# A change to a kernel

A Trainium2 kernel in Tile. Each change is traced through the code before it is run; then its result is given, and at the end why.

## The inputs

From the reference program:

~~~python
D_MODEL = 2048
BATCH = 1
SEQ = 256
DEPTH = 1
MLA_HEADS = 16
MLA_Q_RANK = 512
MLA_KV_RANK = 512
MLA_NOPE = 128
MLA_ROPE = 64
MLA_V = 128
MLA_QK_DIM = MLA_NOPE + MLA_ROPE
ROPE_THETA = 10000.0
FOX_HEADS = 16
FOX_HEAD_DIM = 128
FOX_FORGET_BIAS = 2.0
MLA_WIDTH = MLA_HEADS * MLA_V
FOX_WIDTH = FOX_HEADS * FOX_HEAD_DIM
MIX_WIDTH = MLA_WIDTH + FOX_WIDTH
Q_BLOCK = 128
PEER_HEADS = 8
PEER_QUERY_DIM = 256
PEER_HALF = PEER_QUERY_DIM // 2
PEER_N_KEYS = 128
PEER_N_EXPERTS = PEER_N_KEYS * PEER_N_KEYS
PEER_TOPK = 16
PEER_BLOCK = 128
NORM_EPS = 1e-6
IN_SPLIT_SIZES = (MLA_Q_RANK, MLA_KV_RANK, MLA_ROPE,
                  FOX_WIDTH, FOX_WIDTH, FOX_WIDTH, FOX_HEADS,
                  MLA_WIDTH, FOX_WIDTH)
IN_WIDTH = sum(IN_SPLIT_SIZES)
IN_SPLIT_POINTS = tuple(sum(IN_SPLIT_SIZES[:i + 1]) for i in range(len(IN_SPLIT_SIZES) - 1))
DEPTH_2 = 2
CHUNK = 64
LEFT_CHUNKS = 8
BAND = (LEFT_CHUNKS + 1) * CHUNK
MAX_REL = 128
N_MEM = 256
MIX_WIDTH_2 = D_MODEL
def setup_inputs(seed=0):
    out = dict(first_inputs(seed))
    for name, value in second_inputs(seed + 1).items():
        if name != "x":
            out[name + "_2"] = value
    return out
def setup_inputs(seed=0):
    import zlib
    import numpy as np
    out = dict(_drawn_inputs(seed))
    spreads = {}
    factors = {'mix_norm_g': 3.499,
     'b_gate': 6.941,
     'mla_q_latent_g': 7.222,
     'mla_kv_latent_g': 6.316,
     'mla_q_norm_g': 7.723,
     'mla_k_norm_g': 7.638,
     'fox_q_norm_g': 5.064,
     'fox_k_norm_g': 5.705,
     'mem_2': 7.218,
     'a_rel_bias_2': 8.0,
     'b_gate_w_2': 3.529,
     'b_gate_b_2': 8.0,
     'b_norm_g_2': 8.0,
     'w_mem_kv_2': 6.137}
    for name, (base, spread) in spreads.items():
        noise = np.random.default_rng([zlib.crc32(name.encode()), seed]).standard_normal(out[name].shape)
        drawn = base * np.exp(spread * noise) if base else spread * noise
        out[name] = __import__('jax').numpy.asarray(drawn.astype(out[name].dtype))
    for name, factor in factors.items():
        out[name] = (out[name] * factor).astype(out[name].dtype)
    return out
~~~

## The kernel

This version passes the check below. Parts that the changes do not touch are left out, as marked.

~~~python
import numpy as np
import concourse.bacc as _bacc
import concourse.bass as bass
import concourse.tile as tile
from concourse import bass_utils, mybir
from concourse._compat import with_exitstack
F = mybir.dt.float32
R = mybir.dt.float32r
B16 = mybir.dt.bfloat16
I32 = mybir.dt.int32
U32 = mybir.dt.uint32
AF = mybir.ActivationFunctionType
OP = mybir.AluOpType
AX = mybir.AxisListType
P = 128
D = 2048
KT = 16
NEG = -1.0e30
EPS = 1e-6
# ... lines 20 to 26 stand in the diff
AHEAD = 2
@with_exitstack
def tile_kernel(ctx, tc, a, o):
    nc = tc.nc
    ctx.enter_context(tc.manual_schedule())
    ar = ctx.enter_context(tc.tile_pool(name="ar", bufs=1))
    cp = ctx.enter_context(tc.tile_pool(name="cp", bufs=1))
    wp = ctx.enter_context(tc.tile_pool(name="wp", bufs=SPLIT_BUFS))
    dp = ctx.enter_context(tc.tile_pool(name="dp", bufs=1, space=bass.MemoryType.DRAM))
    ps = ctx.enter_context(tc.tile_pool(name="ps", bufs=2, space=bass.MemoryType.PSUM))
    V, S, G, PE = nc.vector, nc.scalar, nc.gpsimd, nc.tensor
    uid = [0]
    def new(shape, dt=F, cls=None):
        n = 4 if dt != B16 else 2
        for s in shape[1:]:
            n *= s
        if cls is None:
            cls = next(c for c in SIZES if SIZES[c] >= n)
        uid[0] += 1
        return ar.tile(list(shape), dt, tag=cls, bufs=SLOTS[cls], name=f"{cls}_{uid[0]}")
    def const(shape, name, dt=F):
        return cp.tile(list(shape), dt, tag=name, name=name)
    def psum(tag, shape=(P, 512), dt=F):
        uid[0] += 1
        return ps.tile(list(shape), dt, tag=tag, bufs=4 if tag == "acc" else 2, name=f"{tag}_{uid[0]}")
    def row(ap, n, off=0, parts=P):
        return bass.AP(tensor=ap.tensor, offset=off, ap=[[0, parts], [1, n]])
    def load(dst, src):
        nc.sync.dma_start(dst, src)
    tasks = []
    class Task:
# ... lines 58 to 65 left out
        def finish(self):
            while not self.done:
                self.step()
    def spawn(gen):
        t = Task(gen)
        tasks.append(t)
        return t
# ... lines 73 to 77 left out
    def later(n, fn):
        def gen():
            for _ in range(n):
                yield
            fn()
        return spawn(gen())
# ... lines 84 to 87 left out
    def load_raw(i):
        if i < len(srcs):
            ap, kt, n = srcs[i]
            t = wp.tile([P, kt, n], F, tag="raw", bufs=RAW_BUFS, name=f"raw{i}")
            load(t, ap)
            raws[i] = t
    def split(i):
        if i < len(srcs):
            _, kt, n = srcs[i]
            r = raws.pop(i)
            hi = wp.tile([P, kt, n], R, tag="whi", bufs=SPLIT_BUFS, name=f"whi{i}")
            lo = wp.tile([P, kt, n], R, tag="wlo", bufs=SPLIT_BUFS, name=f"wlo{i}")
            S.copy(hi, r)
            V.tensor_sub(lo, r, hi.bitcast(F))
            splits[i] = (hi, lo)
    def nxt():
        i = pos[0]
        pos[0] += 1
        split(i + AHEAD)
        load_raw(i + AHEAD + RAW_BUFS)
        return splits.pop(i)
    def job(src_list, fn):
# ... lines 110 to 124 stand in the diff
            tick()
    def mm3(out, xh, xl, wh, wl, first, last):
        PE.matmul(out, xh, wh, start=first, stop=False)
        PE.matmul(out, xh, wl, start=False, stop=False)
        PE.matmul(out, xl, wh, start=False, stop=last)
    def sel(x, k):
        return x[k // 4][:, k % 4] if isinstance(x, list) else x[:, k]
    def chunk(src_list, xs, after, before=None, n=512):
        def fn():
            if before:
                before()
            xh, xl = xs()
            acc = [psum("acc") for _ in range(2)]
            k0, np_ = 0, len(src_list)
            for pi in range(np_):
                kt = src_list[pi][1]
                hi, lo = nxt()
# ... lines 142 to 151 left out
    def pieces(ap, n=512):
        return [(ap[i], 4, n) for i in range(ap.shape[0])]
    ident = const([P, P], "ident")
# ... lines 155 to 157 left out
    def rstd(ss, n, inv, eps, scale=None):
        r = new([P, n])
        G.tensor_scalar(r, ss, inv, eps, op0=OP.mult, op1=OP.add)
        G.tensor_tensor(r, r, nhalf[:, :n], op=OP.pow)
        return r
    def transposes(ins, evac):
        for b0 in range(0, len(ins), 2):
            nb = min(2, len(ins) - b0)
            pt = psum("bt", (P, 2, 256))
            for b in range(nb):
                for tt in range(2):
                    PE.transpose(pt[:, b, tt * P:(tt + 1) * P], ins[b0 + b][tt], ident)
            evac(b0, nb, pt[:, :nb])
    def evac_split(hi, lo, gain=None):
        def f(b0, nb, pt):
            if gain is None:
                S.copy(hi[:, b0:b0 + nb], pt)
                V.tensor_sub(lo[:, b0:b0 + nb], pt, hi[:, b0:b0 + nb].bitcast(F))
            else:
                for b in range(nb):
                    g = gain[:, b0 + b:b0 + b + 1]
                    S.activation(hi[:, b0 + b], pt[:, b], AF.Copy, scale=g)
                    V.scalar_tensor_tensor(lo[:, b0 + b], pt[:, b], g, hi[:, b0 + b].bitcast(F),
                                           op0=OP.mult, op1=OP.subtract)
        return f
    def square_sums(dst, src, scale):
        junk = new([P, src.shape[2]], cls="b512" if src.shape[2] <= 128 else "k2")
        for j in range(src.shape[1]):
            S.activation(junk, src[:, j], AF.Square, scale=scale, accum_out=dst[:, j:j + 1])
# ... lines 187 to 193 left out
        V.tensor_tensor(t, t, x, op=OP.min)
        S.activation(t, t, AF.Exp)
        V.tensor_scalar(u, t, 1.0, None, op0=OP.add)
# ... lines 197 to 202 left out
        V.tensor_scalar(x, x, 0.0, None, op0=OP.min)
        V.tensor_sub(x, x, t)
    def causal_heads(parts, extra, bias, vt, y):
        prob, probT, rs = {}, {}, {}
        def scores(h):
            pp = parts(h)
            sc = psum("bs", (P, 3, P))
# ... lines 210 to 232 left out
        def trans(h):
            pr = prob.pop(h)
            pt = psum("bt", (P, 3, P))
# ... lines 236 to 240 left out
        def values(h):
            t, r = probT.pop(h), rs.pop(h)
            py = psum("bs", (P, 2, P))
            PE.matmul(py[:, 0], t[:, 0], vt[:, 0, h], start=True, stop=True)
            PE.matmul(py[:, 1], t[:, 1], vt[:, 0, h], start=True, stop=False)
            PE.matmul(py[:, 1], t[:, 2], vt[:, 1, h], start=False, stop=True)
            for tt in range(2):
                S.activation(y[:, tt, h], py[:, tt], AF.Copy, scale=r[:, tt:tt + 1])
        for s in range(6):
            if s >= 2:
                values(s - 2)
            if 1 <= s <= 4:
                trans(s - 1)
            if s < 4:
                scores(s)
# ... lines 256 to 277 stand in the diff
            load(xt[:, tt], a["x"][:, tt])
        part = new([P, 2, 4])
        for tt in range(2):
            square_sums(part[:, tt], heads4(xt[:, tt]), 1.0)
        V.tensor_reduce(ss, part, axis=AX.X, op=OP.add)
        rx = const([P, 2], "rx")
        r = rstd(ss, 2, 1.0 / D, EPS)
        G.tensor_copy(rx, r)
        st["rx"] = rx
# ... lines 287 to 289 left out
        gk = const([P, 8], "g_heads")
# ... lines 291 to 305 left out
    def rope_tables():
# ... lines 307 to 312 left out
        for tt in range(2):
# ... lines 314 to 316 left out
        V.tensor_scalar(k, k, magic, None, op0=OP.subtract)
# ... lines 318 to 325 left out
        S.activation(t, ang, AF.Sin, scale=0.5)
        V.tensor_mul(cs, t, t)
        V.tensor_scalar(cs, cs, -2.0, 1.0, op0=OP.mult, op1=OP.add)
        for nm, scale in (("q", 192.0 ** -0.5), ("k", 1.0)):
            g = new([P, 64])
            load(g, row(a["g_rope_" + nm], 64))
            tb = const([P, 2, 4, 32], "rope_" + nm)
# ... lines 333 to 336 left out
            st["rope_" + nm] = tb
    def rope(dst, src, tb, tt, nh):
        def t(i):
            return tb[:, tt, i].unsqueeze(1).to_broadcast([P, nh, 32])
        x1, x2, o1, o2 = src[:, :, 0:32], src[:, :, 32:64], dst[:, :, 0:32], dst[:, :, 32:64]
        t1 = new([P, nh, 32])
        t2 = new([P, nh, 32])
        G.tensor_tensor(t1, x1, t(0), op=OP.mult)
        G.tensor_tensor(t2, x2, t(1), op=OP.mult)
        G.tensor_tensor(o1, t1, t2, op=OP.subtract)
        t1 = new([P, nh, 32])
        t2 = new([P, nh, 32])
        G.tensor_tensor(t1, x1, t(2), op=OP.mult)
        G.tensor_tensor(t2, x2, t(3), op=OP.mult)
# ... lines 351 to 374 stand in the diff
        ssk = const([P, 2], "kpe_ss")
        lf = new([P, 2, 16])
        bf = new([P, 16])
        load(bf, row(a["b_forget"], 16))
        for tt in range(2):
            r = st["rx"][:, tt:tt + 1]
            V.tensor_scalar(kp[:, tt, 0], acc[tt][:, 0:64], r, None, op0=OP.mult)
            V.scalar_tensor_tensor(lf[:, tt], acc[tt][:, 64:80], r, bf, op0=OP.mult, op1=OP.add)
        cum = const([16, 256], "cum")
        st["kr"], st["ssk"], st["cum"] = kr, ssk, cum
        def gen():
            for tt in range(2):
                square_sums(ssk[:, tt:tt + 1], kp[:, tt], 1.0)
                rope(kr[:, tt], kp[:, tt], st["rope_k"], tt, 1)
            log_sigmoid(lf.rearrange("p a b -> p (a b)"), 32)
            yield
            yield
            pc = psum("bs", (16, 2, P))
            PE.matmul(pc[:, 0], lf[:, 0], st["tri"], start=True, stop=True)
            PE.matmul(pc[:, 1], lf[:, 0], st["ones"], start=True, stop=False)
            PE.matmul(pc[:, 1], lf[:, 1], st["tri"], start=False, stop=True)
            S.activation(cum, pc.rearrange("p a b -> p (a b)"), AF.Copy, scale=-1.0)
        spawn(gen())
# ... lines 398 to 400 left out
    def norm_heads(acc, ss0, inv, key, gain, extra_scale=None, rope_src=None):
        outT = new([P, 4, 256])
        st[key] = outT
# ... lines 404 to 407 left out
        def gen():
            ss = new([P, 8])
# ... lines 410 to 422 left out
            tok = new([P, 2, 4, P])
# ... lines 424 to 449 left out
    def fox(g):
# ... lines 451 to 454 left out
        def v_after(acc):
# ... lines 456 to 458 left out
            def gen():
                qT, kT = st.pop("fqT" + str(g)), st.pop("fkT" + str(g))
                for t in (st["fq_task"], st["fk_task"]):
                    while not t.done:
                        yield
                y = new([P, 2, 4, P])
                def extra(h, out, diag, n):
                    PE.matmul(out, ident[:16, 4 * g + h:4 * g + h + 1].to_broadcast([16, P]), st["cum"][:, :n], start=False, stop=False)
                    PE.matmul(diag, identb, maskb, start=False, stop=True)
                yield from causal_heads(lambda h: [(qT[:, h], kT[:, h])], extra, None, vt, y)
                store_y(4 + g, y)
# ... lines 470 to 474 left out
            return spawn(wait())
        return q_after, k_after, v_after
    def q_rope_after(j):
        def after(acc):
            raw = new([P, 2, 8, 64])
# ... lines 480 to 484 left out
            def gen():
                for tt in range(2):
                    t = new([P, 8, 64])
                    G.tensor_tensor(t, raw[:, tt], raw[:, tt], op=OP.mult)
                    V.tensor_reduce(sq[:, tt], t, axis=AX.X, op=OP.add)
                    rope(rot[:, tt], raw[:, tt], st["rope_q"], tt, 8)
                yield
            spawn(gen())
        return after
    def mla(g):
# ... lines 495 to 503 left out
        def v_after(acc):
# ... lines 505 to 509 left out
            def gen():
                while not (tq.done and tk.done):
                    yield
                y = new([P, 2, 4, P])
                def parts(h):
                    pr = slice(64 * (h % 2), 64 * (h % 2) + 64)
                    return [(qT[:, h], kT[:, h]), (qr[pr, h // 2], kr[pr, h // 2])]
                def extra(h, out, diag, n):
                    PE.matmul(diag, identb, maskb, start=False, stop=True)
                yield from causal_heads(parts, extra, None, vt, y)
                store_y(g, y)
            st["att", g] = spawn(gen())
        return q_after, k_after, v_after
    jobs.append(start)
    xs = lambda: st["x"]
# ... lines 525 to 535 stand in the diff
        if g % 2 == 0:
            chunk(pieces(a["wq_up"][g // 2:g // 2 + 1]), cq, q_rope_after(g // 2))
        chunk(pieces(a["wq_up"][2 + g:3 + g]), cq, q)
        chunk(pieces(a["wkv_up"][g:g + 1]), ckv, k)
        chunk(pieces(a["wkv_up"][4 + g:5 + g]), ckv, v)
# ... lines 541 to 545 left out
    def gate(c):
        def before():
            bg = new([P, 512])
            load(bg, row(a["b_gate"], 512, off=512 * c))
            y = new([P, 2, 512])
            load(y, yd[c])
            st["gin", c] = (bg, y)
        def after(acc):
            bg, y = st.pop(("gin", c))
            hi, lo = new([P, 4, 256], R), new([P, 4, 256], R)
            st["mT", c] = (hi, lo)
            z = new([P, 2, 512])
            for tt in range(2):
                V.scalar_tensor_tensor(z[:, tt], acc[tt], st["rx"][:, tt:tt + 1], bg, op0=OP.mult, op1=OP.add)
            def gen():
                S.activation(z, z, AF.Sigmoid)
                G.tensor_tensor(z, z, y, op=OP.mult)
                yield
                yield
# ... lines 565 to 571 stand in the diff
                if kg == 0 and n == 0:
                    xa = new([P, 2, D], cls="k16")
                    load(xa, a["x"])
                    st["xa"] = xa
                acc = [psum("acc") for _ in range(2)]
                for j in range(2):
                    c = 2 * kg + j
                    st["mT_task", c].finish()
                    mh, ml = st["mT", c]
                    hi, lo = nxt()
                    for k in range(4):
                        for tt in range(2):
                            tk = slice(tt * P, tt * P + P)
                            mm3(acc[tt], mh[:, k, tk], ml[:, k, tk], hi[:, k], lo[:, k],
                                j == 0 and k == 0, j == 1 and k == 3)
                    if j == 1:
                        xa = st["xa"]
                        for tt in range(2):
                            xc = xa[:, tt, n * 512:(n + 1) * 512]
                            V.tensor_tensor(xc, acc[tt], xc, op=OP.add)
                        if kg == 3:
                            x_ready(n)
                    tick()
            job([(a["w_out"][2 * kg + j, n], 4, 512) for j in range(2)], fn)
# ... lines 596 to 612 stand in the diff
                r = rstd(ss, 2, 1.0 / D, EPS)
                rh = const([P, 2], "rh")
                G.tensor_copy(rh, r)
                st["rh"] = rh
                load(xd, xa)
            yield
        st["xr", n] = spawn(gen())
# ... lines 620 to 629 left out
    gd = dp.tile([8, P, P, 32], F, name="gd")
    ad = dp.tile([32, P, 1024], F, name="ad")
    xd = dp.tile([P, 2, D], F, name="xd")
    slot = {}
    def peer_start():
# ... lines 635 to 637 left out
        io = const([P, P], "iota")
# ... lines 639 to 644 left out
    def peer_q(c):
        def after(acc):
            tok = new([P, 2, 512])
# ... lines 648 to 650 left out
            def gen():
# ... lines 652 to 656 left out
                for tt in range(2):
# ... lines 658 to 661 left out
                    sc = new([P, 4, P])
# ... lines 663 to 681 left out
    def route():
# ... lines 683 to 685 left out
        sT = {}
        for nm in ("i1", "i2"):
            sT[nm] = new([P, 256])
        ghT, glT = new([P, 256], R), new([P, 256], R)
        for tt in range(2):
# ... lines 691 to 698 left out
            hi, lo = new([P, 8, 16]), new([P, 8, 16])
# ... lines 700 to 704 left out
            for which, sel, nm in ((0, hi, "i1"), (1, lo, "i2")):
                for h0 in range(0, 8, 2):
# ... lines 707 to 711 left out
                    V.tensor_reduce(slot[nm][:, tt, 16 * h0:16 * h0 + 32].rearrange("p (h k) -> p h k", h=2), eq,
                                    axis=AX.X, op=OP.add)
                    yield
            nm8, sm = new([P, 8]), new([P, 8])
            V.tensor_scalar(nm8, ts[:, :, 0], -1.0, None, op0=OP.mult)
            V.tensor_tensor(ts, ts, nm8.unsqueeze(2).to_broadcast([P, 8, 16]), op=OP.add)
            S.activation(ts, ts, AF.Exp)
            V.tensor_reduce(sm, ts, axis=AX.X, op=OP.add)
            V.reciprocal(sm, sm)
            V.tensor_tensor(slot["gt"][:, tt].rearrange("p (h k) -> p h k", h=8), ts,
                            sm.unsqueeze(2).to_broadcast([P, 8, 16]), op=OP.mult)
            yield
            pt = psum("bt", (P, 3, P))
            for i, nm in enumerate(("i1", "i2", "gt")):
                PE.transpose(pt[:, i], slot[nm][:, tt], ident)
            tk = slice(tt * P, tt * P + P)
            V.tensor_copy(sT["i1"][:, tk], pt[:, 0])
            V.tensor_copy(sT["i2"][:, tk], pt[:, 1])
            S.copy(ghT[:, tk], pt[:, 2])
            V.tensor_sub(glT[:, tk], pt[:, 2], ghT[:, tk].bitcast(F))
# ... lines 732 to 757 stand in the diff
            for tt in range(2):
                V.tensor_scalar(tok[:, tt], acc[tt], st["rh"][:, tt:tt + 1], None, op0=OP.mult)
            aT = new([P, 4, 256])
            def gen():
                yield
                transposes([[tok[:, tt, b * P:(b + 1) * P] for tt in range(2)] for b in range(4)],
                           lambda b0, nb, pt: S.activation(aT[:, b0:b0 + nb], pt, AF.Gelu))
                yield
# ... lines 766 to 772 stand in the diff
        load(gt.rearrange("p b i t -> p b (i t)"),
             gd[:, :, 4 * c:4 * c + 4].rearrange("b p i t -> p b (i t)"))
        st["vin", c] = (at, gt)
    def gate_mul(c):
        at, gt = st.pop(("vin", c))
        hi, lo = new([P, 4, 256], R), new([P, 4, 256], R)
        V.tensor_tensor(at.rearrange("p i (b t) -> p i b t", b=8), at.rearrange("p i (b t) -> p i b t", b=8),
                        gt.rearrange("p b i t -> p i b t"), op=OP.mult)
        S.copy(hi, at)
        V.tensor_sub(lo, at, hi.bitcast(F))
        st["w", c] = (hi, lo)
    def expert_v(c0, last):
# ... lines 785 to 799 stand in the diff
                if n in (2, 3) and not last:
                    gate_mul(c0 + n)
                acc = [psum("acc") for _ in range(2)]
                for j in range(2):
                    wh, wl = st["w", c0 + j]
                    hi, lo = nxt()
                    for k in range(4):
                        for tt in range(2):
                            tk = slice(tt * P, tt * P + P)
                            mm3(acc[tt], wh[:, k, tk], wl[:, k, tk], hi[:, k], lo[:, k],
                                j == 0 and k == 0, j == 1 and k == 3)
                    if j == 1:
                        xa = st["xa"]
                        for tt in range(2):
                            xc = xa[:, tt, n * 512:(n + 1) * 512]
                            V.tensor_tensor(xc, acc[tt], xc, op=OP.add)
                        if last:
                            mem_tile(n)
                            x2_ready(n)
                            if n == 3:
                                load(xd, xa)
                    tick()
            job([(a["peer_v"][c0 + j, n], 4, 512) for j in range(2)], fn)
    def mem_tile(j):
        if j == 0:
            st["mem"] = ([], [])
        raw = new([P, 4, 256])
# ... lines 827 to 842 stand in the diff
        def after(acc):
# ... lines 844 to 854 stand in the diff
                           lambda b0, nb, pt: V.tensor_copy(outT[:, b0:b0 + nb], pt))
            st[key + "_task"] = spawn(gen())
        return after
    def to_tokens(key):
        def after(acc):
            vt = new([P, 2, 4, P])
            st[key] = vt
            for tt in range(2):
                S.copy(vt[:, tt].rearrange("p h d -> p (h d)"), acc[tt])
        return after
    def mem_kv(l):
        chunk(pieces(a["w_mem_kv"][l, 0]), lambda: st["mem"], to_heads("memk", 1.0))
        chunk(pieces(a["w_mem_kv"][l, 1]), lambda: st["mem"], to_tokens("memv"))
    def gate_logits(l):
# ... lines 869 to 875 stand in the diff
            load(gw, a["gate_w"][l])
            load(gb, row(a["gate_b"], 256, off=256 * l))
            def gen():
                yield
                pt = psum("bt", (16, 2, P))
                for tt in range(2):
                    PE.transpose(pt[:, tt], tok[:, tt], ident)
                lrT = new([16, 2, P])
                V.tensor_copy(lrT, pt)
                yield
                pl = psum("bs", (P, 2, 256))
                for tt in range(2):
                    PE.matmul(pl[:, tt], lrT[:, tt], gw, start=True, stop=True)
                V.tensor_tensor(lg, pl, gb.unsqueeze(1).to_broadcast([P, 2, 256]), op=OP.add)
                f = lg.rearrange("p a b -> p (a b)")
                log_sigmoid(f, 512)
                V.tensor_scalar(f, f, 1.0 / 16, None, op0=OP.mult)
            st["lg_task"] = spawn(gen())
        return after
    def gla(l):
# ... lines 896 to 899 left out
        def gen():
# ... lines 901 to 910 left out
            ss = new([P, 2, 4])
# ... lines 912 to 960 left out
    def band(l, g):
# ... lines 962 to 965 left out
        def gen():
            while not (tq.done and tk.done):
                yield
            bs = new([P, 4, 2, P])
            load(bs, a["a_bias"][l, :, 4 * g:4 * g + 4])
            yield from causal_heads(lambda h: [(qT[:, h], kT[:, h])], None, lambda h: bs[:, h], vt, y)
        st["y_task", g] = spawn(gen())
    def memory(l):
# ... lines 974 to 977 left out
        def gen():
# ... lines 979 to 981 left out
            for s in range(6):
# ... lines 983 to 991 left out
                if 1 <= s <= 4:
                    h = s - 1
                    pr, r = pend.pop(("p", h))
                    pt = psum("bt", (P, 4, P))
# ... lines 996 to 1000 left out
                if s < 4:
                    h = s
                    sc = psum("bs", (P, 2, 256))
# ... lines 1004 to 1014 left out
    def z_gate(i):
        def after(acc):
            st["y_task", i].finish()
            y = st["y", i]
            z = new([P, 2, 512])
            if i == 0:
                st["yT"] = ([], [])
            hi, lo = new([P, 4, 256], R), new([P, 4, 256], R)
            st["yT"][0].append(hi)
            st["yT"][1].append(lo)
            for tt in range(2):
                S.activation(z[:, tt], acc[tt], AF.Silu)
            G.tensor_tensor(z, z, y.rearrange("p a h d -> p a (h d)"), op=OP.mult)
            def gen():
                yield
                transposes([[z[:, tt, b * P:(b + 1) * P] for tt in range(2)] for b in range(4)], evac_split(hi, lo))
# ... lines 1031 to 1068 stand in the diff
                    if n == 0:
                        st["yT_task", pi].finish()
                    hi, lo = nxt()
                    for k in range(4):
                        for tt in range(2):
                            tk = slice(tt * P, tt * P + P)
                            mm3(acc[tt], yh[pi][:, k, tk], yl[pi][:, k, tk], hi[:, k], lo[:, k],
                                pi == 0 and k == 0, pi == 3 and k == 3)
                    if pi == 3:
                        xa = st["xa"]
                        for tt in range(2):
                            xc = xa[:, tt, n * 512:(n + 1) * 512]
                            V.scalar_tensor_tensor(xc, xc, ALPHA, acc[tt], op0=OP.mult, op1=OP.add)
# ... lines 1082 to 1094 stand in the diff
        def av_after(g):
            def f(acc):
                to_tokens("av")(acc)
                band(l, g)
            return f
        def mq_after(acc):
            to_heads("mq", 128.0 ** -0.5)(acc)
            memory(l)
        def reload():
            st["xa"] = new([P, 2, D], cls="k16")
            load(st["xa"], xd)
# ... lines 1106 to 1121 stand in the diff
    jobs.append(lambda: st.__setitem__("route", spawn(route())))
    for c in range(32):
        expert_u(c)
    for c0 in range(0, 32, 2):
        expert_v(c0, c0 == 30)
    for l in range(2):
        layer(l)
    run()
def prep(inp):
    f = lambda n: np.asarray(inp[n])
    d = {}
    x = f("x")[0]
    ca = np.ascontiguousarray
    d["xT"] = ca(x.T.reshape(16, 128, 256).transpose(1, 0, 2))
    d["x"] = ca(x.reshape(2, 128, 2048).transpose(1, 0, 2))
    d["positions"] = ca(f("positions")[0].reshape(2, 128).T)
    def tiles(w):
        k, n = w.shape
# ... lines 1140 to 1153 stand in the diff
    d["wkv_up"] = tiles(np.concatenate([w[:, :, :128].reshape(512, 2048), w[:, :, 128:].reshape(512, 2048)], 1))[:, 0]
    d["w_out"] = ca(tiles(f("w_out")[0]).transpose(1, 0, 2, 3, 4))
    d["g_mix"] = ca(f("mix_norm_g")[0].reshape(16, 128).T)
    d["g_ffn"] = ca(f("ffn_norm_g")[0].reshape(16, 128).T)
    d["g_lat"] = ca(np.concatenate([f("mla_q_latent_g")[0].reshape(4, 128), f("mla_kv_latent_g")[0].reshape(4, 128)]).T)
    gq, gk = f("mla_q_norm_g")[0], f("mla_k_norm_g")[0]
    fq, fk = f("fox_q_norm_g")[0], f("fox_k_norm_g")[0]
    d["g_heads"] = ca(np.stack([gq[:128], gk[:128], fq, fk, fq, fk, fq, fk], 1))
    d["g_rope_q"], d["g_rope_k"] = ca(gq[128:]), ca(gk[128:])
    d["b_forget"], d["b_gate"] = ca(f("b_forget")[0]), ca(f("b_gate")[0])
    d["w_peer_q"] = tiles(f("w_peer_q")[0])
    d["sub_keys"] = ca(f("peer_sub_keys")[0].reshape(16, 128, 128).transpose(2, 0, 1))
    d["peer_u"] = ca(f("peer_u")[0].reshape(128, 32, 4, 4, 4, 128).transpose(1, 3, 5, 4, 2, 0)).reshape(32, 4, 128, 4, 512)
    d["peer_v"] = ca(f("peer_v")[0].reshape(128, 32, 4, 4, 512).transpose(1, 3, 0, 2, 4))
# ... lines 1168 to 1177 stand in the diff
    d["ln_g"], d["ln_b"] = ca(f("ln_g_2")), ca(f("ln_b_2"))
    ii = np.arange(128)
    dist = ii[:, None] - ii[None, :]
    far = f("a_rel_bias_2")[:, :, np.clip(dist + 128, -128, 128) + 128]
    near = np.where(ii[None, :] // 64 > ii[:, None] // 64, np.float32(NEG), f("a_rel_bias_2")[:, :, dist + 128])
    d["a_bias"] = ca(np.stack([far, near], 3).transpose(0, 2, 1, 3, 4))
    lev = np.zeros((128, 8, 128), np.float32)
    msk = np.zeros((128, 8, 128), np.float32)
    for s, h in enumerate((64, 32, 16, 8, 4, 2, 1)):
        edge = (ii // (2 * h)) * 2 * h + h - 1
        t, u = ii[:, None], ii[None, :]
        lev[:, s] = np.where(u > edge, (t > edge) & (t <= u), (t > u) & (t <= edge))
# ... lines 1190 to 1212 left out
~~~

## The check

Each version is built for the chip and then run in the instruction-level simulator with its race detector on. The run must end, and the outputs must be finite and agree with the reference within bounds. A version can fail by a data race, a semaphore race, a deadlock, NaN or inf, wrong values, a read of memory that it has not written, or a refusal by the build. The simulator fills memory that was never written with NaN and refuses most reads of bytes that still belong to an earlier tile. Tile gives a tile its slot at its first write; tiles of one tag take their slots in the order in which the code first writes them, while other ready work may be reordered; a deadlock over slots is found when the kernel is built.

## Change 1, to the kernel above

~~~diff
--- before.py
+++ after.py
@@ -20,7 +20,7 @@
 LN_EPS = 1e-5
 ALPHA = 4.0 ** 0.25
 PI = 3.141592653589793
-SLOTS = {"b64": 24, "b512": 6, "k1": 12, "k2": 10, "k4": 11, "k16": 3}
+SLOTS = {"b64": 24, "b512": 6, "k1": 12, "k2": 10, "k4": 19, "k16": 1}
 SIZES = {"b64": 64, "b512": 512, "k1": 1024, "k2": 2048, "k4": 4096, "k16": 16384}
 RAW_BUFS = 3
 SPLIT_BUFS = 3
@@ -110,15 +110,6 @@
         srcs.extend(src_list)
         jobs.append(fn)
     def run():
-        for i in range(AHEAD):
-            load_raw(i)
-        for i in range(AHEAD, AHEAD + RAW_BUFS):
-            pass
-        for i in range(AHEAD):
-            split(i)
-            load_raw(AHEAD + i)
-        for i in range(2 * AHEAD, AHEAD + RAW_BUFS):
-            load_raw(i)
         for fn in jobs:
             fn()
         while tasks:
@@ -256,22 +247,28 @@
             yield
     st = {}
     def start():
-        c = a["c_ident"]
-        load(ident, c)
+        gm = const([P, KT], "g_mix")
+        load(gm, a["g_mix"])
+        st["x"] = ([], [])
+        for i in range(4):
+            xr = new([P, 4, 256])
+            load(xr, a["xT"][:, 4 * i:4 * i + 4])
+            if i < AHEAD + RAW_BUFS:
+                load_raw(i)
+            xh, xl = new([P, 4, 256], R), new([P, 4, 256], R)
+            for j in range(4):
+                g = gm[:, 4 * i + j:4 * i + j + 1]
+                S.activation(xh[:, j], xr[:, j], AF.Copy, scale=g)
+                V.scalar_tensor_tensor(xl[:, j], xr[:, j], g, xh[:, j].bitcast(F), op0=OP.mult, op1=OP.subtract)
+            st["x"][0].append(xh)
+            st["x"][1].append(xl)
+            if i < AHEAD:
+                split(i)
+        load_raw(4)
+    def start2():
+        load(ident, a["c_ident"])
         V.memset(nhalf, -0.5)
         V.tensor_copy(identb, ident)
-        gm = const([P, KT], "g_mix")
-        load(gm, a["g_mix"])
-        xr = new([P, KT, 256], cls="k16")
-        xh, xl = new([P, KT, 256], R), new([P, KT, 256], R)
-        for k in range(0, KT, 4):
-            load(xr[:, k:k + 4], a["xT"][:, k:k + 4])
-            for j in range(k, k + 4):
-                g = gm[:, j:j + 1]
-                S.activation(xh[:, j], xr[:, j], AF.Copy, scale=g)
-                V.scalar_tensor_tensor(xl[:, j], xr[:, j], g, xh[:, j].bitcast(F), op0=OP.mult, op1=OP.subtract)
-        st["x"] = (xh, xl)
-    def start2():
         xt = new([P, 2, D], cls="k16")
         ss = new([P, 2])
         for tt in range(2):
@@ -351,24 +348,34 @@
         G.tensor_tensor(o2, t1, t2, op=OP.add)
     def latent(which):
         def after(acc):
-            ss = new([P, 2])
+            ss, part = new([P, 2]), new([P, 2, 2])
             hi, lo = new([P, 4, 256], R), new([P, 4, 256], R)
             st[which] = (hi, lo)
+            halves = [t if isinstance(t, tuple) else (t[:, 0:256], t[:, 256:512]) for t in acc]
             def gen():
                 for tt in range(2):
-                    square_sums(ss[:, tt:tt + 1], acc[tt].unsqueeze(1), st["rx"][:, tt:tt + 1])
+                    for i, t in enumerate(halves[tt]):
+                        square_sums(part[:, tt, i:i + 1], t.unsqueeze(1), st["rx"][:, tt:tt + 1])
+                V.tensor_reduce(ss, part, axis=AX.X, op=OP.add)
                 r = rstd(ss, 2, 1.0 / 512, EPS)
                 G.tensor_mul(r, r, st["rx"])
                 yield
                 tok = new([P, 2, 512])
                 for tt in range(2):
-                    V.tensor_scalar(tok[:, tt], acc[tt], r[:, tt:tt + 1], None, op0=OP.mult)
+                    n = 0
+                    for t in halves[tt]:
+                        w = t.shape[1]
+                        V.tensor_scalar(tok[:, tt, n:n + w], t, r[:, tt:tt + 1], None, op0=OP.mult)
+                        n += w
                 yield
                 g = st["g_lat"][:, 0:4] if which == "cq" else st["g_lat"][:, 4:8]
                 transposes([[tok[:, tt, b * P:(b + 1) * P] for tt in range(2)] for b in range(4)],
                            evac_split(hi, lo, g))
             st[which + "_task"] = spawn(gen())
         return after
+    def kv_after(acc):
+        kpe_after([t[:, 216:296] for t in acc])
+        latent("ckv")([(half["a"][tt][:, 0:296], acc[tt][:, 0:216]) for tt in range(2)])
     def kpe_after(acc):
         kp = const([P, 2, 1, 64], "kpe")
         kr = const([P, 2, 1, 64], "kpe_rot")
@@ -525,11 +532,12 @@
     w1 = a["w1"]
     chunk(pieces(w1[0]), xs, latent("cq"))
     jobs.insert(1, start2)
-    chunk(pieces(w1[1]), xs, latent("ckv"), before=rope_tables)
-    chunk([(a["w1s"], KT, 80)], xs, kpe_after, n=80)
+    half = {}
+    chunk(pieces(a["w1s"][0], 296), xs, lambda acc: half.update(a=acc), before=rope_tables, n=296)
+    chunk(pieces(a["w1s"][1], 296), xs, kv_after, n=296)
     def fox_jobs(g):
         for j, f in enumerate(fox(g)):
-            chunk(pieces(w1[2 + 3 * g + j]), xs, f)
+            chunk(pieces(w1[1 + 3 * g + j]), xs, f)
     def mla_jobs(g):
         q, k, v = mla(g)
         cq, ckv = lambda: st["cq"], lambda: st["ckv"]
@@ -565,7 +573,7 @@
                 transposes([[z[:, tt, b * P:(b + 1) * P] for tt in range(2)] for b in range(4)],
                            evac_split(hi, lo))
             st["mT_task", c] = spawn(gen())
-        chunk(pieces(w1[14 + c]), xs, after, before=before)
+        chunk(pieces(w1[13 + c]), xs, after, before=before)
     def wout(kg):
         for n in range(4):
             def fn(n=n):
@@ -596,17 +604,19 @@
     def x_ready(n):
         if n == 0:
             st["x_ss"] = new([P, 2, 4])
-            st["h2"] = (new([P, KT, 256], R), new([P, KT, 256], R))
+            st["h2"] = ([], [])
             gf = const([P, KT], "g_ffn")
             load(gf, a["g_ffn"])
             st["g_ffn"] = gf
-        xa, (hi, lo) = st["xa"], st["h2"]
+        xa, hi, lo = st["xa"], new([P, 4, 256], R), new([P, 4, 256], R)
+        st["h2"][0].append(hi)
+        st["h2"][1].append(lo)
         def gen():
             junk = new([P, 512])
             for tt in range(2):
                 S.activation(junk, xa[:, tt, n * 512:(n + 1) * 512], AF.Square, accum_out=st["x_ss"][:, tt, n:n + 1])
             transposes([[xa[:, tt, (4 * n + b) * P:(4 * n + b + 1) * P] for tt in range(2)] for b in range(4)],
-                       evac_split(hi[:, 4 * n:4 * n + 4], lo[:, 4 * n:4 * n + 4], st["g_ffn"][:, 4 * n:4 * n + 4]))
+                       evac_split(hi, lo, st["g_ffn"][:, 4 * n:4 * n + 4]))
             if n == 3:
                 ss = new([P, 2])
                 V.tensor_reduce(ss, st["x_ss"], axis=AX.X, op=OP.add)
@@ -732,26 +742,30 @@
             yield
             for tb in range(4 * tt, 4 * tt + 4):
                 stage = new([P, P, 32])
-                for t0 in range(32 * tb, 32 * tb + 32, 4):
-                    pg = psum("bs", (P, 4, P))
-                    ohs = []
-                    for t in range(t0, t0 + 4):
-                        oh, rh, rl = (new([P, P], R) for _ in range(3))
+                ohs = None
+                for t0 in list(range(32 * tb, 32 * tb + 32, 4)) + [None]:
+                    prev, ohs = ohs, None
+                    if t0 is not None:
+                        ohs = (t0, *(new([P, 4, P], R) for _ in range(3)))
                         io = st["iota"]
-                        G.tensor_scalar(oh, io, sT["i1"][:, t:t + 1], None, op0=OP.is_equal)
-                        V.tensor_scalar(rh, io, sT["i2"][:, t:t + 1], ghT[:, t:t + 1].bitcast(F),
-                                        op0=OP.is_equal, op1=OP.mult)
-                        V.tensor_scalar(rl, io, sT["i2"][:, t:t + 1], glT[:, t:t + 1].bitcast(F),
-                                        op0=OP.is_equal, op1=OP.mult)
-                        ohs.append((oh, rh, rl))
-                    for j, (oh, rh, rl) in enumerate(ohs):
-                        PE.matmul(pg[:, j], oh, rh, start=True, stop=False)
-                        PE.matmul(pg[:, j], oh, rl, start=False, stop=True)
-                    q = t0 - 32 * tb
-                    S.copy(stage[:, :, q:q + 4], pg.rearrange("p j i -> p i j"))
-                    yield
-                yield
-                load(gd[tb], stage)
+                        for j in range(4):
+                            t = t0 + j
+                            G.tensor_scalar(ohs[1][:, j], io, sT["i1"][:, t:t + 1], None, op0=OP.is_equal)
+                            for dst, g in ((ohs[2], ghT), (ohs[3], glT)):
+                                V.tensor_scalar(dst[:, j], io, sT["i2"][:, t:t + 1], g[:, t:t + 1].bitcast(F),
+                                                op0=OP.is_equal, op1=OP.mult)
+                    if prev is not None:
+                        p0, oh, rh, rl = prev
+                        pg = psum("bs", (P, 4, P))
+                        for j in range(4):
+                            PE.matmul(pg[:, j], oh[:, j], rh[:, j], start=True, stop=False)
+                            PE.matmul(pg[:, j], oh[:, j], rl[:, j], start=False, stop=True)
+                        q = p0 - 32 * tb
+                        S.copy(stage[:, :, q:q + 4], pg.rearrange("p j i -> p i j"))
+                    if t0 is not None:
+                        yield
+                later(0, lambda tb=tb, stage=stage: load(gd[tb], stage))
+                yield
     def expert_u(c):
         def after(acc):
             tok = new([P, 2, 512])
@@ -766,7 +780,14 @@
                 yield
                 load(ad[c], aT.rearrange("p a b -> p (a b)"))
             st["u", c] = spawn(gen())
-        chunk(pieces(a["peer_u"][c]), lambda: st["h2"], after)
+        def before():
+            if c == 30:
+                st["route"].finish()
+                later(2, lambda: (gate_in(0), gate_in(1)))
+            if c == 31:
+                gate_mul(0)
+                gate_mul(1)
+        chunk(pieces(a["peer_u"][c]), lambda: st["h2"], after, before=before)
     def gate_in(c):
         at, gt = new([P, 4, 256]), new([P, 8, 4, 32])
         load(at.rearrange("p a b -> p (a b)"), ad[c])
@@ -785,15 +806,8 @@
         for n in range(4):
             def fn(n=n):
                 if n == 0 and c0 == 0:
-                    st["route"].finish()
                     st["xa"] = new([P, 2, D], cls="k16")
                     load(st["xa"], xd)
-                    for c in range(32):
-                        st["u", c].finish()
-                    for c in range(2):
-                        gate_in(c)
-                    for c in range(2):
-                        gate_mul(c)
                 if n == 0 and not last:
                     gate_in(c0 + 2)
                     gate_in(c0 + 3)
@@ -827,16 +841,18 @@
         load(raw, a["memT"][:, 4 * j:4 * j + 4])
         hi, lo = new([P, 4, 256], R), new([P, 4, 256], R)
         S.copy(hi, raw)
-        V.tensor_sub(lo, raw, hi.bitcast(F))
+        G.tensor_tensor(lo, raw, hi.bitcast(F), op=OP.subtract)
         st["mem"][0].append(hi)
         st["mem"][1].append(lo)
     def x2_ready(n, plain=True):
         if n == 0:
-            st["x2"] = (new([P, KT, 256], R), new([P, KT, 256], R))
-        xa, (hi, lo) = st["xa"], st["x2"]
+            st["x2"] = ([], [])
+        xa, hi, lo = st["xa"], new([P, 4, 256], R), new([P, 4, 256], R)
+        st["x2"][0].append(hi)
+        st["x2"][1].append(lo)
         def gen():
             transposes([[xa[:, tt, (4 * n + b) * P:(4 * n + b + 1) * P] for tt in range(2)] for b in range(4)],
-                       evac_split(hi[:, 4 * n:4 * n + 4], lo[:, 4 * n:4 * n + 4]))
+                       evac_split(hi, lo))
             yield
         return spawn(gen())
     def to_heads(key, scale):
@@ -844,11 +860,8 @@
             tok = new([P, 2, 512])
             outT = new([P, 4, 256])
             st[key] = outT
-            ab = scale if isinstance(scale, tuple) else (scale,)
-            w = 512 // len(ab)
-            for tt in range(2):
-                for i, sc in enumerate(ab):
-                    S.activation(tok[:, tt, i * w:i * w + w], acc[tt][:, i * w:i * w + w], AF.Copy, scale=sc)
+            for tt in range(2):
+                S.activation(tok[:, tt], acc[tt], AF.Copy, scale=scale)
             def gen():
                 yield
                 transposes([[tok[:, tt, b * P:(b + 1) * P] for tt in range(2)] for b in range(4)],
@@ -869,7 +882,7 @@
         def after(acc):
             tok = new([P, 2, 16])
             for tt in range(2):
-                S.copy(tok[:, tt], acc[tt][:, 0:16])
+                S.copy(tok[:, tt], acc[tt])
             lg = new([P, 2, 256])
             st["lg"] = lg
             gw, gb = new([16, 256]), new([P, 256])
@@ -1031,38 +1044,40 @@
             st["yT_task", i] = spawn(gen())
         return after
     def out2(l):
-        def normed():
+        def rows(n):
+            gb = new([P, 2, 512])
+            load(gb[:, 0], row(a["ln_g"], 512, off=D * l + 512 * n))
+            load(gb[:, 1], row(a["ln_b"], 512, off=D * l + 512 * n))
+            st["gb", n] = gb
+        def gen():
             xa, mv = st["xa"], st["stats"]
-            for n in range(4):
-                gb = new([P, 2, 512])
-                load(gb[:, 0], row(a["ln_g"], 512, off=D * l + 512 * n))
-                load(gb[:, 1], row(a["ln_b"], 512, off=D * l + 512 * n))
-                st["gb", n] = gb
-            ag = new([P, 2, 2])
+            ag, nb = new([P, 2, 2]), new([P, 2])
             for tt in range(2):
                 V.bn_aggr(ag[:, tt], mv[:, tt])
             r = rstd(ag[:, :, 1], 2, 1.0, LN_EPS)
+            V.scalar_tensor_tensor(nb, ag[:, :, 0], -1.0, r, op0=OP.mult, op1=OP.mult)
             for n in range(4):
                 gb = st.pop(("gb", n))
                 for tt in range(2):
                     xc = xa[:, tt, n * 512:(n + 1) * 512]
-                    V.tensor_scalar(xc, xc, ag[:, tt, 0:1], r[:, tt:tt + 1], op0=OP.subtract, op1=OP.mult)
+                    S.activation(xc, xc, AF.Identity, scale=r[:, tt:tt + 1], bias=nb[:, tt:tt + 1])
                     V.tensor_tensor(xc, xc, gb[:, 0], op=OP.mult)
                     V.tensor_tensor(xc, xc, gb[:, 1], op=OP.add)
                     if l == 1:
                         load(o[:, tt, n * 512:(n + 1) * 512], xc)
-        def gen():
-            normed()
+                if l == 0:
+                    yield
+                    x2_ready(n)
             if l == 0:
                 yield
-                for n in range(4):
-                    x2_ready(n)
-                    yield
-                load(xd, st["xa"])
+                load(xd, xa)
         for n in range(4):
             def fn(n=n):
                 if n == 0:
                     st["stats"] = new([P, 2, 4, 6])
+                if n == 2:
+                    for i in range(4):
+                        rows(i)
                 yh, yl = st["yT"]
                 acc = [psum("acc") for _ in range(2)]
                 for pi in range(4):
@@ -1082,13 +1097,28 @@
                             V.bn_stats(st["stats"][:, tt, n], xc)
                         if n == 3:
                             st["ln_task"] = spawn(gen())
-                    if n == 3 and l == 0:
+                    if n == 1 and l == 0:
                         mem_tile(pi)
                     tick()
             job(pieces(a["w_out_2"][l, n]), fn)
     def layer(l):
         w = a["w2"][l]
         xs2 = lambda: st["x2"]
+        def bq_after(acc):
+            gate_logits(l)([t[:, 256:272] for t in acc])
+            st["bqk"] = new([P, 4, 256])
+            to_pairs(acc, 0, 0.125)
+        def bk_after(acc):
+            to_pairs(acc, 2, 1.0)
+        def to_pairs(acc, b, scale):
+            tok, outT = new([P, 2, 256]), st["bqk"]
+            for tt in range(2):
+                S.activation(tok[:, tt], acc[tt][:, 0:256], AF.Copy, scale=scale)
+            def gen():
+                yield
+                transposes([[tok[:, tt, i * P:(i + 1) * P] for tt in range(2)] for i in range(2)],
+                           lambda b0, nb, pt: V.tensor_copy(outT[:, b + b0:b + b0 + nb], pt))
+            st["bqk_task"] = spawn(gen())
         def bv_after(acc):
             to_tokens("bv")(acc)
             gla(l)
@@ -1106,16 +1136,16 @@
         mem_kv(l)
         if l == 1:
             jobs.append(lambda: st["ln_task"].finish())
-        chunk(pieces(w[0]), xs2, to_heads("bqk", (0.125, 1.0)))
-        chunk([(a["w2s"][l], KT, 16)], xs2, gate_logits(l), n=16)
-        chunk(pieces(w[1]), xs2, bv_after)
+        chunk(pieces(a["w2q"][l], 272), xs2, bq_after, n=272)
+        chunk(pieces(a["w2k"][l], 256), xs2, bk_after, n=256)
+        chunk(pieces(w[0]), xs2, bv_after)
         for g in range(2):
-            chunk(pieces(w[2 + 3 * g]), xs2, to_heads("aq", 128.0 ** -0.5))
-            chunk(pieces(w[3 + 3 * g]), xs2, to_heads("ak", 1.0))
-            chunk(pieces(w[4 + 3 * g]), xs2, av_after(g))
-        chunk(pieces(w[8]), xs2, mq_after)
+            chunk(pieces(w[1 + 3 * g]), xs2, to_heads("aq", 128.0 ** -0.5))
+            chunk(pieces(w[2 + 3 * g]), xs2, to_heads("ak", 1.0))
+            chunk(pieces(w[3 + 3 * g]), xs2, av_after(g))
+        chunk(pieces(w[7]), xs2, mq_after)
         for i in range(4):
-            chunk(pieces(w[9 + i]), xs2, z_gate(i), before=reload if i == 3 else None)
+            chunk(pieces(w[8 + i]), xs2, z_gate(i), before=reload if i == 3 else None)
         out2(l)
     for c in range(4):
         peer_q(c)
@@ -1140,14 +1170,14 @@
         return ca(w.reshape(k // 512, 4, 128, n // 512, 512).transpose(3, 0, 2, 1, 4))
     w = f("w_in")[0]
     o = np.cumsum([0, 512, 512, 64, 2048, 2048, 2048, 16, 2048, 2048])
-    cols = [np.arange(0, 1024)]
+    cols = [np.arange(0, 512)]
     for g in range(4):
         for j in range(3):
             cols.append(np.arange(o[3 + j] + 512 * g, o[3 + j] + 512 * g + 512))
     cols.append(np.arange(o[7], o[9]))
     d["w1"] = tiles(w[:, np.concatenate(cols)])
-    sm = np.concatenate([np.arange(o[2], o[3]), np.arange(o[6], o[7])])
-    d["w1s"] = ca(w[:, sm].reshape(16, 128, 80).transpose(1, 0, 2))
+    sm = np.concatenate([np.arange(o[1], o[3]), np.arange(o[6], o[7])])
+    d["w1s"] = ca(w[:, sm].reshape(4, 4, 128, 2, 296).transpose(3, 0, 2, 1, 4))
     w = f("w_q_up")[0].reshape(512, 16, 192)
     d["wq_up"] = tiles(np.concatenate([w[:, :, 128:].reshape(512, 1024), w[:, :, :128].reshape(512, 2048)], 1))[:, 0]
     w = f("w_kv_up")[0].reshape(512, 16, 256)
@@ -1168,10 +1198,12 @@
     d["memT"] = ca(f("mem_2")[0].T.reshape(16, 128, 256).transpose(1, 0, 2))
     q = np.cumsum([0, 1024, 1024, 1024, 1024, 256, 256, 512, 512, 16, 512, 512])
     r = lambda i, j=0: np.arange(q[i] + 512 * j, q[i] + 512 * j + 512)
-    cols = np.concatenate([r(4), r(6), r(0), r(1), r(2), r(0, 1), r(1, 1), r(2, 1), r(9), r(3), r(3, 1), r(7), r(10)])
+    cols = np.concatenate([r(6), r(0), r(1), r(2), r(0, 1), r(1, 1), r(2, 1), r(9), r(3), r(3, 1), r(7), r(10)])
     w = f("w_in_2")
     d["w2"] = np.stack([tiles(w[l][:, cols]) for l in range(2)])
-    d["w2s"] = ca(w[:, :, q[8]:q[9]].reshape(2, 16, 128, 16).transpose(0, 2, 1, 3))
+    half = lambda m: ca(m.reshape(2, 4, 4, 128, -1).transpose(0, 1, 3, 2, 4))
+    d["w2q"] = half(np.concatenate([w[:, :, q[4]:q[5]], w[:, :, q[8]:q[9]]], 2))
+    d["w2k"] = half(w[:, :, q[5]:q[6]])
     d["w_mem_kv"] = np.stack([tiles(m) for m in f("w_mem_kv_2")])
     d["w_out_2"] = np.stack([tiles(m) for m in f("w_out_2")])
     d["gate_w"], d["gate_b"], d["b_norm_g"] = ca(f("b_gate_w_2")), ca(f("b_gate_b_2")), ca(f("b_norm_g_2"))
~~~

### Trace

1. Hunks in order.
- `SLOTS`: k4 11→19, k16 3→1.
- `run`: weight prologue removed; `start` gains it, and x becomes 4+4 k4 tiles. The ident load, the `nhalf` memset and the `identb` copy move to `start2`.
- `latent`: two partial sums of squares; `kv_after` joins two PSUM halves.
- Jobs: `w1s` is two 296-wide halves; `w1` indices drop by one.
- `x_ready`, `x2_ready`: lists of k4 tiles.
- `route`: one-hots become [P,4,P] (k2), software-pipelined; the gd store goes through `later(0, …)`.
- `expert_u`: `before` at c=30 and 31 takes over the first `gate_in`/`gate_mul`.
- `mem_tile`: subtract moves to G. `to_heads` loses its tuple scale.
- `out2`: early `rows`, LN on S, mem tiles at n=1.
- `layer` and `prep`: `w2q`, `w2k`, shifted `w2`.

2. Space. k4 adds 8·4096 = 32768 bytes; k16 drops 2·16384 = 32768. The sum is unchanged. The raw, whi and wlo tags keep their [P,4,512] maximum of 8192 bytes, since 4·296·4 = 4736.

3. Does the prologue still feed `nxt`? In `start`: load_raw 0, split 0, load 1, split 1, load 2, load 3, load 4. Raws 2, 3, 4 fill the three slots, and raw 3 and 4 reuse slots whose splits are already emitted. The first `nxt` does split(2), load_raw(5), so no index is skipped. `start` runs inside `run`, after all `srcs.extend`. `ident`, `nhalf` and `identb` are written in `start2`, job 1, before the first chunk; `start` uses none of them.

4. Weight columns. o[1]=512, o[3]=1088, o[6]=7232, o[7]=7248, so `sm` has 576+16 = 592 = 2·296 columns. Half 1 begins at latent column 296: 216 latent columns, then 64 kpe, then 16 forget. `t[:, 216:296]` and the 296+216 split agree. `part[:, tt, i:i+1]` is filled for both tt and i before the reduce. The second table has q[4]=4096, q[5]=4352, q[6]=4608, q[8]=5632, q[9]=5648: w2q is 256+16 = 272, w2k is 256. Removing `r(4)` shifts every w2 index by one, and the uses 0, 1–6, 7, 8–11 match. For w1, 1+3g+j and 13+c match too.

5. Can the two-chunk hold of "acc" deadlock? The tag has four slots. cq takes 0,1; half a takes 2,3; half b takes 0,1; the following chunk needs two of the four tiles of half a and half b read first. Those reads are `latent` gen step 1 (S squares) and step 2 (V `tensor_scalar`). The chunk's tick lines are left out. With the printed form of `wout`, where the completion work precedes `tick()`, step 1 is emitted at half b's last tick and step 2 after the next chunk's piece m. Before step 2, V only has split(m+2), whose wlo slot comes from piece m-1, already complete on PE. So V reaches the read and PE resumes. Were the tick before `after`, step 2 would stand behind split(m+3), which needs piece m: a cycle. The printed lines do not show that form, so this remains a residual risk.

6. k4 in the x phase: x holds 8, leaving 11, the old count. In the x2 phase 8 are likewise held, leaving 11. At the last expert_v, before n=3, there are w 4 + mem 6 + x2 6 + raw 1 = 17; at n=3 the w tiles' last matmuls precede `mem_tile(3)`. It fits.

7. k4 in `out2(0)`: yT 8 + mem 8 + gb 4 = 20 against 19. Does gb 3 block the sync queue for ever? Let m be n=2, pi=0. `rows` precedes nxt(m), but raw m+4 was loaded at nxt(m-1). gb 3 holds back load_raw(m+5), so S and V stop at split(m+5), emitted at nxt(m+3). Split(m+4), emitted at nxt(m+2), is already past. PE runs m to m+3, then m+4, which is n=3, pi=0; its acc slots are those of n=1, whose V reads were emitted before m. Piece m+4 is the last reader of yT[0], which frees two slots, and gb 3 loads. The shortage resolves itself, even with one more tile held.

8. k16 with one slot. The order is xt, `wout` xa, eight `stage` tiles, `expert_v` xa, and in each of the two layers `ws` of `gla` and then the reload. Each predecessor's readers are emitted before the next first write, provided `stage` is checked. At tick t the last copy occurs and `later(0)` is spawned. At t+1 route only builds one-hots, because `prev` is None, and the store is emitted. At t+2 the next stage is first written. The store is ahead.

9. That fails if `st["route"].finish()` must run several tb at once, since the store tasks would not be stepped. Route yields: each tb gives 8+1 = 9, four give 36, plus 8 for the `top16` loop over h, 8 for the index loop and two others, 54 per tt and 108 for both, some hidden, beside the first waits for the `pq` tasks. Ticks over c=0..29 at four each are 120. Route should end before c=30.

10. Is gd complete before `gate_in(0)`? A pending `later(0)` store is emitted on its first step, while `later(2)` acts on its third. `gate_in` thus comes at c=30's third tick, before c=31's `gate_mul`. `ad` and `gd` are DRAM tiles, so the writes are tracked. k4 at c=31: h2 8 + vin 4 + w 4 + tok 1 = 17. The removed `st["u", c].finish()` calls leave u31 to ticks during expert_v(0), long before gate_in(31) at c0=28.

11. Route one-hots: 3 k2 tiles per group with two groups alive is 6 of 10. `pg` is 2 KiB, one bank; each j group opens and closes before the next. The Trainium skill's PSUM page says a first_mm clears bits and not data, so earlier finished columns survive.

12. `bqk`: q writes blocks 0,1 and k writes 2,3. `bqk_task` is overwritten by k's task, but q's has had four more ticks. `gate_logits` receives a 16-wide slice per tt.

13. LN: nb = -mean·r, and Identity(r·x+nb) equals the old expression. Scale and bias are [P,1] operands, the per-partition pointer form the Trainium skill's ScalarE page describes. x2_ready(3) is spawned on about the fifth step, with nine ticks available (one plus eight in mem_kv), so the transposes precede w2q. G's subtract in `mem_tile` has SBUF operands only, and the GPSIMD page's ban on PSUM is not met.

14. Weighing: no certain fault. The riskiest new access is the deferred read of the two halves while the next chunk claims two of their slots, closed by V having only split(m+2) ahead under a tick after `after`. The 20-against-19 k4 count is closed by `yh[0]`'s last matmul at n=3. The forecast is a pass, with a slot deadlock as the main alternative.

Verdict before the run: it passes the check (chance of passing: 73 in 100).

### Result

The version passed the check.

## Why change 1 passed

A near version deadlocked:

~~~text
DeadlockException: Deadlock detected!
Tile k16_909_8857 (needed by I-8939, InstTensorCopy from kernel.py::764) is waiting for a slot of tag 'k16' of pool 'ar' (bufs=1); all of that tag's slots are held by k16_864_8378.
Tile raw193_8944 (needed by I-8945, InstDMACopy from kernel.py::55) is waiting for a slot of tag 'raw' of pool 'wp' (bufs=3); all of that tag's slots are held by raw190_8760, raw191_8821, raw192_8889.
If the tiles on a line above must be live at the same time, raise bufs= for their tag or give some of them another tag.
  line 1238, in kernel: with tile.TileContext(nc) as tc:
~~~

From that version to this one:

~~~diff
--- before.py
+++ after.py
@@ -765,5 +765,6 @@
                     if t0 is not None:
                         yield
-                later(1, lambda tb=tb, stage=stage: load(gd[tb], stage))
+                later(0, lambda tb=tb, stage=stage: load(gd[tb], stage))
+                yield
     def expert_u(c):
         def after(acc):
~~~

The tightest place is `k16`, cut to one slot, which all eight `stage` tiles of `route` must share. By Tile's rule a tile takes its slot at its first write, and under `tc.manual_schedule()` each engine keeps the written order, so the store that reads the old stage must not stand in its queue behind work that waits for the first `S.copy` into the next or for work behind it; the simplest way is to emit it before that copy.

In this version the task's last copy is followed by `later(0, lambda tb=tb, stage=stage: load(gd[tb], stage))` and then `yield`. On the next step `route` only builds one-hots, since `prev` is `None`; the step after that makes the first write. The store task, due on its first step, is ahead by then.

The near version had `later(1, …)` and no second `yield`. `route` ran on into the next `tb` within the same step, and wrote the new stage one step later, while the store needed two steps of its own task. The message fits: `k16_909_8857` waits at an `InstTensorCopy`, likely that `S.copy`, for the slot of `k16_864_8378`, likely the previous stage. The stuck raw load is likely a link of the cycle: the splits queue behind that copy on S, and the load stands ahead of the store on the sync queue.

The rule comes from the code and the message. The old kernel had three `k16` slots and emitted `load(gd[tb], stage)` inside `route` itself.

On a chip. No chip run of this version is shown, and a pass in the simulator leaves that open.

The trace in hindsight. The forecast was right. Step 8 decided it: it placed the last copy at tick t, the store at t+1 and the next stage's first write at t+2, which is the order the near version lost. One count is short: step 10's 17 `k4` tiles at c=31 leave out `aT`, which is `k4` as well and can be live beside `tok`, so it is 18, and that still fits the 19 slots. Step 9 counted 54 yields per `tt` and 108 for both against 120 ticks, but rested partly on left-out lines. Step 5 assumed the completion work precedes `tick()` in `chunk`, whose end is also left out. The pass settles both doubts for this build: neither the held PSUM halves nor `st["route"].finish()` ends in a deadlock. The same holds for the 20 tiles against 19 `k4` slots in step 7. The slot deadlock named as the main alternative is not in this version.

To carry over. When a tag shared by successive tiles is cut to one slot, `tc.manual_schedule()` fixes the order on each engine and the old tile's reader is deferred to another task, count steps from its last write: the reader must be emitted before anything on its own queue that waits for the next tile's first write or for work behind it, most simply before that first write.
